# A change to a kernel

A Trainium2 kernel in raw Bass. Each change is traced through the code before it is run; then its result is given, and at the end why.

## The inputs

From the reference program:

~~~python
D_MODEL = 2048
BATCH = 1
SEQ = 256
DEPTH = 1
N_META = 16
GRID_W = 64
Q_BLOCK = 128
HEAD_DIM = 128
MIX_WIDTH = D_MODEL
A_WIDTH = MIX_WIDTH // 2
A_HEADS = A_WIDTH // HEAD_DIM
A_KV_HEADS = 2
A_GROUP = A_HEADS // A_KV_HEADS
B_WIDTH = MIX_WIDTH - A_WIDTH
B_V_DIM = HEAD_DIM
B_QK_DIM = HEAD_DIM // 2
B_HEADS = B_WIDTH // B_V_DIM
ROPE_THETA = 10000.0
NORM_EPS = 1e-6
A_Q_COLS = A_HEADS * HEAD_DIM
A_KV_COLS = A_KV_HEADS * HEAD_DIM
A_GATE_COLS = A_WIDTH
B_QK_COLS = B_HEADS * 2 * B_QK_DIM
B_V_COLS = B_HEADS * B_V_DIM
B_GATE_COLS = B_WIDTH
IN_PROJ_SIZES = (A_Q_COLS, A_KV_COLS, A_KV_COLS, A_GATE_COLS,
                 B_QK_COLS, B_QK_COLS, B_V_COLS, B_GATE_COLS)
IN_PROJ_WIDTH = sum(IN_PROJ_SIZES)
SPLIT_POINTS = tuple(int(c) for c in np.cumsum(IN_PROJ_SIZES)[:-1])
CHUNK = 64
LEFT_CHUNKS = 8
BAND = LEFT_CHUNKS + 1
N_HEADS = 16
HEAD_DIM_2 = 64
ATTN_WIDTH = N_HEADS * HEAD_DIM_2
MAX_REL = 128
POOL_WINDOWS = (2, 4, 8, 16)
EPS = 1e-6
def setup_inputs(seed=0):
    out = dict(first_inputs(seed))
    for name, value in second_inputs(seed + 1).items():
        if name != "x":
            out[name + "_2"] = value
    return out
def setup_inputs(seed=0):
    import zlib
    import numpy as np
    out = dict(_drawn_inputs(seed))
    spreads = {}
    factors = {'q_norm_g': 8.0,
     'k_norm_g': 8.0,
     'lambda_q1': 2.761,
     'lambda_k2': 8.0,
     'subln_g': 3.221,
     'post_norm_g': 3.805,
     'norm_mix_2': 7.481,
     'rel_bias_2': 30.648,
     'pool_scale_2': 8.0,
     'norm_ffn_2': 21.121,
     'norm_final_2': 7.42}
    for name, (base, spread) in spreads.items():
        noise = np.random.default_rng([zlib.crc32(name.encode()), seed]).standard_normal(out[name].shape)
        drawn = base * np.exp(spread * noise) if base else spread * noise
        out[name] = __import__('jax').numpy.asarray(drawn.astype(out[name].dtype))
    for name, factor in factors.items():
        out[name] = (out[name] * factor).astype(out[name].dtype)
    return out
~~~

## The kernel

This version passes the check below. Parts that the changes do not touch are left out, as marked.

~~~python
import numpy as np
import concourse.bass as bass
from concourse import mybir
from concourse.alu_op_type import AluOpType as ALU
F32 = mybir.dt.float32
F32R = mybir.dt.float32r
ACT = mybir.ActivationFunctionType
AX = mybir.AxisListType.X
P = 128
D = 2048
KT = D // P
TOK = 256
TT = TOK // P
# ... lines 14 to 16 left out
CW = 512
# ... lines 18 to 22 left out
SCALE_B = 0.125
# ... lines 24 to 26 left out
FF_CHUNKS = DFF // CW
# ... lines 28 to 36 left out
Q_LOOP = Q_FF + 3
LOOPS = FF_CHUNKS - 2
Q_TAIL = Q_LOOP + 3 * LOOPS
# ... lines 40 to 45 left out
U_TAIL = U_LOOP + 8 * LOOPS
# ... lines 47 to 57 left out
XT_PARTS = ((0, 2), (2, 4), (4, 8), (8, 12), (12, 16))
# ... lines 59 to 69 left out
    return 16 <= n < ITEMS1
GATE_STEPS = ((11, 6), (12, 2), (12, 3))
G_X, G_Y, G_H1, G_POOL, G_ATT, G_MERGED, G_H2, G_FF = 0, 8, 16, 24, 28, 32, 40, 48
# ... lines 73 to 81 stand in the diff
    def __init__(self, engine, sem):
        self.engine, self.sem, self.n = engine, sem, 0
    def step(self, instruction):
        instruction.then_inc(self.sem, 1)
        self.n = self.n + 1
        return self.n
    def after(self, n):
        self.engine.wait_ge(self.sem, n)
def build(nc, t, out):
    from contextlib import ExitStack
    ctx = ExitStack()
    with ctx:
        base = (nc.sbuf_base + 63) // 64 * 64
        top = [base]
        def place(name, shape, dt=F32, at=None):
            size = 4 * int(np.prod(shape[1:]))
            if at is None:
                at = top[0]
                top[0] = at + (size + 31) // 32 * 32
            return nc.alloc_sbuf_tensor_at(name, shape, dt, offset=at)
        raw = place("raw", [P, 4, 4, CW])
        whi = place("whi", [P, 4, 2, CW], F32R)
        wlo = place("wlo", [P, 4, 2, CW], F32R)
        xres = place("xres", [P, TT, D])
        o_ybuf = top[0]
        ybuf = place("ybuf", [P, TT, D])
        o_h = top[0]
        hboth = place("hboth", [P, 2, KT, TOK], F32R)
        hhi, hlo = hboth[:, 0], hboth[:, 1]
# ... lines 111 to 117 left out
        ident, gcol = start_c[:, 0:P], start_c[:, P:P + 56]
# ... lines 119 to 171 left out
        gates = place("gates", [P, KT, TOK], at=o_ybuf)
        gate_now = place("gate_now", [P, 4, TOK], at=o_stg)
        msum = place("msum", [P, 4, TOK], at=o_p)
# ... lines 175 to 180 stand in the diff
        sqj = place("sqj", [P, CW], at=o_ybuf + 8192)
        outb = place("outb", [P, TT, D], at=o_r)
        invc = place("invc", [P, 4, 16], at=o_s + 2048)
        pair = [ctx.enter_context(nc.psum_tensor(f"acc{p}", [P, TT, CW], F32)) for p in range(2)]
        acc = [[pair[p][:, i, :] for i in range(TT)] for p in range(2)]
        sbank = [ctx.enter_context(nc.psum_tensor(f"scores{i}", [P, CW], F32)) for i in range(2)]
        aux = [ctx.enter_context(nc.psum_tensor(f"aux{i}", [P, CW], F32)) for i in range(2)]
# ... lines 188 to 196 left out
        ssy = st[:, 60:68].rearrange("p (i c) -> p i c", c=4)
        rp = st[:, 68:70]
# ... lines 199 to 202 left out
        sso = st[:, 92:100].rearrange("p (i c) -> p i c", c=4)
        r4 = st[:, 100:102]
        def sem(name):
            return ctx.enter_context(nc.semaphore(name))
        raw_in = [sem(f"raw_in{u}") for u in range(4)]
        hi_ready, lo_ready, piece_used = sem("hi_ready"), sem("lo_ready"), sem("piece_used")
        stat_hi, stat_ready = sem("stat_hi"), sem("stat_ready")
        meta_scaled, meta_hi, meta_stat = sem("meta_scaled"), sem("meta_hi"), sem("meta_stat")
        rows_taken = sem("rows_taken")
        aux_ready = sem("aux_ready")
# ... lines 213 to 216 left out
        lam_in, grow_in, poolw_in, gfin_in = sem("lam_in"), sem("grow_in"), sem("poolw_in"), sem("gfin_in")
        bias2_in = sem("bias2_in")
        out_done = sem("out_done")
        squares1, var1, rstd1 = sem("squares1"), sem("var1"), sem("rstd1")
        rope_tables, zeroed, half_set, lam_sums, lam_exp, lam_ready = (
            sem("rope_tables"), sem("zeroed"), sem("half_set"), sem("lam_sums"), sem("lam_exp"), sem("lam_ready"))
        evicted = sem("evicted")
        turned = sem("turned")
        rbc_ready = sem("rbc_ready")
        scores_ready, biased, negmax, exped, probs = sem("scores_ready"), sem("biased"), sem("negmax"), sem("exped"), sem("probs")
        pt_ready, osq, ovar, attended, y_scaled = sem("pt_ready"), sem("osq"), sem("ovar"), sem("attended"), sem("y_scaled")
        alibi_ready, rope_squares, roped = sem("alibi_ready"), sem("rope_squares"), sem("roped")
        qk_taken = sem("qk_taken")
        silu_a, gated = sem("silu_a"), sem("gated")
        ysq, post_scaled, yvar, yrstd, h1_ready, h1sq, h1var, h1rstd = (
            sem("ysq"), sem("post_scaled"), sem("yvar"), sem("yrstd"), sem("h1_ready"), sem("h1sq"), sem("h1var"),
            sem("h1rstd"))
        mask_set, pooled, gate_b, merged_a, merged = (
# ... lines 235 to 246 stand in the diff
        def block_taken(b, half=1):
            return (evicted, EVICTED[b]) if b in EVICTED else (turned, TURNED[b, half])
        def use_taken(n):
            if n < U_MIX:
                blocks = [(b, h) for b in range(Q_MIX) for h in range(2) if use_of(b, h) == n]
                b, half = blocks[-1]
                if Q_WOUT <= b < Q_W2:
                    return post_scaled, b - Q_WOUT + 1
# ... lines 255 to 261 left out
        def late(pe, q, j, transpose_group, aux_bank, aux_used):
# ... lines 263 to 284 left out
        def stat_home(s):
# ... lines 286 to 300 left out
                return ahi[:, k:k + 2, :], alo[:, k:k + 2, :], None
            if s < G_H2:
                k = 2 * (s - G_MERGED)
# ... lines 304 to 313 stand in the diff
        def evict2(act, prev, banks, pieces):
            act.wait_ge(piece_used, pieces)
            if prev == 4:
                act.wait_ge(h1rstd, 1)
            for i in range(TT):
                done = nc.scalar.activation(v2[:, i, (prev - 4) * CW:(prev - 3) * CW], banks[i][:], ACT.Copy, scale=r2[:, i:i + 1])
            done.then_inc(evicted, 1)
        def sigmoid_a(act, c):
            act.wait_ge(turned, TURNED[Q_W2 + 8 + c, "scaled"])
# ... lines 323 to 326 left out
        def branch_sum(dve, c, half, k, done):
            dve.wait_ge(piece_used, 8 * (Q_MIX + 2 * c + 1) + 4 * k + 2 * half + 2)
# ... lines 329 to 336 left out
        def branch_b(dve, chain, c):
# ... lines 338 to 342 left out
            nc.vector.tensor_tensor(y, y, gate_now[:], ALU.add).then_inc(merged, 1)
        @block.tensor
        def _(pe):
            uses = [0]
            free_at = [None, None]
            def aux_bank():
                b = uses[0] % 2
                if free_at[b] is not None:
                    pe.wait_ge(*free_at[b])
                return aux[b]
            def aux_used(name, free):
# ... lines 354 to 359 stand in the diff
                    hi, lo = whi[:, slot, k, :], wlo[:, slot, k, :]
                    for i in range(TT):
                        sh, sl = stat(kt0 + k, i)
                        nc.tensor.matmul(banks[i][:], sh, hi, start=start, stop=False)
                        nc.tensor.matmul(banks[i][:], sh, lo, start=False, stop=False)
                        done = nc.tensor.matmul(banks[i][:], sl, hi, start=False, stop=stop)
                done.then_inc(piece_used, 1)
            def piece_turned(j, banks, hi_of, lo_of, first=None):
                for k in range(2):
                    kt = 2 * j + k
                    if first is not None:
                        pe.wait_ge(*first[k])
                    for c in range(4):
                        o = banks[c // 2][:, c % 2 * TOK:(c % 2 + 1) * TOK]
                        hi, lo = (w[:, j % 4, k, c * P:(c + 1) * P] for w in (whi, wlo))
                        nc.tensor.matmul(o, hi, hi_of[:, kt, 0:TOK], start=kt == 0 and c % 2 == 0, stop=False)
                        nc.tensor.matmul(o, hi, lo_of[:, kt, 0:TOK], start=False, stop=False)
                        done = nc.tensor.matmul(o, lo, hi_of[:, kt, 0:TOK], start=False, stop=kt == KT - 1 and c % 2 == 1)
                done.then_inc(piece_used, 1)
            def piece_halved(j, p):
                for k in range(4):
                    kt = 4 * (j % 4) + k
                    for c in range(2):
                        at = 256 * (k % 2) + c * P
                        hi, lo = (w[:, j % 4, k // 2, at:at + P] for w in (whi, wlo))
# ... lines 385 to 389 left out
            def piece_summed(slot, p, both, kt0, tiles=KT):
                for k in range(4):
                    kt = kt0 + k
                    for c in range(2):
                        at = 256 * (k % 2) + c * P
                        hi, lo = (w[:, slot, k // 2, at:at + P] for w in (whi, wlo))
# ... lines 396 to 436 left out
            def y_stat(kt, i):
                hi, lo = (yhi, ylo) if kt < 8 else (hhi, hlo)
# ... lines 439 to 441 left out
            def transpose_group(s, src, kt):
                bank = aux_bank()
                for k in range(2):
                    for i in range(TT):
                        done = nc.tensor.transpose(bank[:, k * TOK + i * P:k * TOK + (i + 1) * P],
                                                   src[:, i, (kt + k) * P:(kt + k + 1) * P], ident)
                done.then_inc(aux_ready, 1)
                aux_used(("stat", s), (stat_ready, s + 1))
# ... lines 450 to 583 left out
            for c in range(4):
                b = Q_WOUT + c
                for j in range(8):
# ... lines 587 to 589 left out
                            y_group(G_Y + s)
                    if c == 0:
                        pe.wait_ge(stat_ready, G_Y + j + 1)
# ... lines 593 to 606 stand in the diff
                    g = 8 * b + j
                    attention(g)
                    if c == 0 and 1 <= j < 7:
                        h1_chunk(G_H1 + j + 1)
                        transpose_group(G_H1 + j + 1, xres, 2 * (j + 1))
                    if c == 1 and j == 1:
# ... lines 613 to 619 stand in the diff
                        pe.wait_ge(*use_taken(n - 2))
                    pe.wait_ge(lo_ready, g + 1)
# ... lines 622 to 628 stand in the diff
                for half_q in range(2):
                    q = Q_MIX + 2 * c + half_q
                    for j in range(8):
                        g = 8 * q + j
                        late(pe, q, j, transpose_group, aux_bank, aux_used)
# ... lines 634 to 636 left out
                        pe.wait_ge(lo_ready, g + 1)
                        if half_q == 0:
                            piece_summed(g % 4, n % 2, hboth, 4 * (j % 4))
                        else:
                            if c == 0 and j == 0:
                                pe.wait_ge(stat_ready, G_ATT + 4)
# ... lines 643 to 672 left out
            def f_stat(buf):
                return lambda kt, i: (fhi[buf][:, kt, i * P:(i + 1) * P], flo[buf][:, kt, i * P:(i + 1) * P])
            with pe.Fori(0, LOOPS) as i:
# ... lines 676 to 691 left out
                for j in range(8):
                    if j in (0, 4):
                        pe.wait_ge(ff_up_sum, 2 * i + 3 + j // 4)
                    pe.wait_ge(lo_ready, g0 + 16 + j + 1)
                    piece_summed(j % 4, (U_LOOP + j // 4) % 2, hboth, 4 * (j % 4))
            last = FF_CHUNKS - 1
            for j in range(8):
                if j in (0, 4):
                    pe.wait_ge(ff_gate_sum, 2 * last + 1 + j // 4)
                pe.wait_ge(lo_ready, 8 * Q_TAIL + j + 1)
                piece_summed(j % 4, (U_TAIL + j // 4) % 2, hboth, 4 * (j % 4))
            for j in range(8):
                m = j // 2
                if j in (0, 2):
                    pe.wait_ge(ff_up_sum, 2 * last + 1 + m)
                if j in (4, 6):
# ... lines 708 to 721 stand in the diff
                return bass.AP(tensor=ap.tensor, offset=0, ap=[[0, P], [1, n]])
            def quad(q, srcs):
                for u in range(4):
                    sp.wait_ge(lo_ready, 8 * (q - 1) + 2 * u + 2)
                    sp.dma_start(raw[:, u], srcs[u].rearrange("(k p) n -> p k n", p=P)).then_inc(raw_in[u], 16)
            def halved_block(q, w, c0):
                for u in range(4):
                    sp.wait_ge(lo_ready, 8 * (q - 1) + 2 * u + 2)
# ... lines 730 to 732 left out
            def branch_block(q, ws, c0):
                for u in range(4):
                    sp.wait_ge(lo_ready, 8 * (q - 1) + 2 * u + 2)
# ... lines 736 to 743 left out
            first = [w.rearrange("(k p) n -> p k n", p=P) for w in column_block(w1, W1[0][2] * CW)]
            def x_part(c):
                lo, hi = XT_PARTS[c]
# ... lines 747 to 765 left out
            for q in range(1, Q_WOUT):
                c0 = W1[q][2] * CW
# ... lines 768 to 773 left out
            for c in range(12):
# ... lines 775 to 778 left out
                if c == 1:
                    sp.wait_ge(stat_ready, G_Y + 8)
                    sp.dma_start(invc[:], t["invc_t"]).then_inc(poolw_in, 16)
                    sp.dma_start(poolw[:], t["pool_w_2"][0].rearrange("g (k p) e -> p (g k) e", p=P)).then_inc(poolw_in, 16)
# ... lines 783 to 790 left out
            sp.wait_ge(merged, 4)
            sp.dma_start(gfin[:], rows(t["norm_final_2"], D)).then_inc(gfin_in, 16)
            with sp.Fori(0, LOOPS) as i:
                quad(Q_LOOP + 3 * i, row_block(wdn, i * CW))
                halved_block(Q_LOOP + 1 + 3 * i, wgu, DFF + (i + 1) * CW)
                halved_block(Q_LOOP + 2 + 3 * i, wgu, (i + 2) * CW)
# ... lines 797 to 808 stand in the diff
            def split(q, j):
                g = 8 * q + j
                if isinstance(g, int) and g == 0:
                    act.wait_ge(first_in, 16)
                    nc.scalar.activation(whi[:, 0, 0], raw[:, 0, 0], ACT.Copy).then_inc(first_hi, 1)
                    nc.scalar.activation(whi[:, 0, 1], raw[:, 0, 1], ACT.Copy).then_inc(hi_ready, 1)
                    return
                if isinstance(g, int) and g == 1:
# ... lines 817 to 822 stand in the diff
            def stat_group(s):
                hi, _, g = stat_home(s)
# ... lines 825 to 830 stand in the diff
                    for k in range(2):
                        done = nc.scalar.activation(hi[:, k, :], xt[:, 2 * s + k, :], ACT.Copy, scale=gcol[:, g + k:g + k + 1])
                    done.then_inc(stat_hi, 1)
                    return
                act.wait_ge(aux_ready, use["stat", s])
                bank = aux[(use["stat", s] - 1) % 2]
                if g is None:
                    nc.scalar.activation(hi, bank[:], ACT.Copy).then_inc(stat_hi, 1)
                else:
                    nc.scalar.activation(hi[:, 0, :], bank[:, 0:TOK], ACT.Copy, scale=gcol[:, g:g + 1])
                    nc.scalar.activation(hi[:, 1, :], bank[:, TOK:CW], ACT.Copy, scale=gcol[:, g + 1:g + 2]).then_inc(stat_hi, 1)
            def attention_early(g):
                n = item_at(g, 7, 6)
                if n is not None:
                    for i in range(2 if is_a(n) else 1):
                        act.wait_ge(aux_ready, use["pt", n, i])
# ... lines 847 to 854 left out
                if n is not None and is_b(n):
                    act.wait_ge(aux_ready, use["o", n])
                    nc.scalar.activation(junk2[:], aux[(use["o", n] - 1) % 2][:, 0:HD], ACT.Square,
                                         accum_out=sm[:, n, 4:5]).then_inc(osq, 1)
            def attention(g):
                b, a = item_at(g, 4, 3), item_at(g, 3)
                n = a if a is not None and is_a(a) else b if b is not None and not is_a(b) else None
                if n is not None:
                    act.wait_ge(negmax, n + 1)
                    for i in range(2):
                        keys = KEYS if n < ITEMS1 else P * (i + 1)
                        e = pslot(n)[:, i, 0:keys]
                        done = nc.scalar.activation(e, sbank[i][:, 0:KEYS] if is_a(n) else e, ACT.Exp,
                                                    bias=sm[:, n, i:i + 1], scale=SCALE_A if is_a(n) else 1.0,
                                                    accum_out=sm[:, n, 2 + i:3 + i])
# ... lines 870 to 877 left out
            def block1_side(b, j):
                prev = b - 1
                if j == 2 and prev in EVICTED:
# ... lines 881 to 889 left out
                    for i in range(TT):
                        done = nc.scalar.activation(dst[:, i, :], acc[use_of(prev) % 2][i][:], ACT.Silu if what == "gb" else ACT.Copy,
                                                    scale=ss[:, i:i + 1])
# ... lines 893 to 943 left out
            for b in range(Q_WOUT):
                for j in range(8):
# ... lines 946 to 961 left out
                    if b == 1 and j < 2:
                        act.wait_ge(xres_in, 16)
                        nc.scalar.activation((vb, qta)[j][:].rearrange("p a b -> p (a b)")[:, 0:D], xres[:, j, :], ACT.Square,
                                             accum_out=ss[:, j:j + 1]).then_inc(squares1, 1)
# ... lines 966 to 984 left out
            for c in range(4):
                b = Q_WOUT + c
                for j in range(8):
# ... lines 988 to 1000 left out
                    if c and j == 2:
                        y_squares(act, b - 1)
# ... lines 1003 to 1012 stand in the diff
                        stat_group(G_H1 + 7)
                    if c == 0 and j > 2:
                        stat_group(G_H1 + j - 1)
                        if j >= 4:
                            k = j - 4
                            for i in range(TT):
                                act.wait_ge(h1_ready, TT * (k + 1) + i + 1)
                                done = nc.scalar.activation(tmp[:, 0, :], xres[:, i, k * CW:(k + 1) * CW], ACT.Square,
                                                            accum_out=ssx[:, i, k:k + 1])
                                chain.after(chain.step(done)) if (i, k) != (TT - 1, 3) else done.then_inc(h1sq, 1)
                    attention(8 * b + j)
                    prev = c - 1
                    if c in (1, 2) and j == 3:
                        act.wait_ge(h1_ready, 10)
# ... lines 1027 to 1104 left out
            last = FF_CHUNKS - 1
            for j in range(8):
                split(Q_TAIL, j)
                if j == 4:
                    gate_silu(last)
            for j in range(8):
                split(Q_TAIL + 1, j)
                if j == 4:
# ... lines 1113 to 1134 stand in the diff
            def split(q, j):
                g = 8 * q + j
                if isinstance(g, int) and g == 0:
                    for k, (half_hi, half_lo) in enumerate(((first_hi, first_lo), (hi_ready, lo_ready))):
                        dve.wait_ge(half_hi, 1)
# ... lines 1140 to 1152 stand in the diff
                        done = nc.vector.scalar_tensor_tensor(lo[:, k, :], xt[:, 2 * s + k, :], gcol[:, g + k:g + k + 1],
                                                              hi[:, k, :].bitcast(F32), ALU.mult, ALU.subtract)
                    done.then_inc(stat_ready, 1)
                    return
                bank = aux[(use["stat", s] - 1) % 2]
                if g is None:
                    nc.vector.tensor_tensor(lo, bank[:], hi.bitcast(F32), ALU.subtract).then_inc(stat_ready, 1)
                else:
                    nc.vector.scalar_tensor_tensor(lo[:, 0, :], bank[:, 0:TOK], gcol[:, g:g + 1], hi[:, 0, :].bitcast(F32),
                                                   ALU.mult, ALU.subtract)
                    nc.vector.scalar_tensor_tensor(lo[:, 1, :], bank[:, TOK:CW], gcol[:, g + 1:g + 2], hi[:, 1, :].bitcast(F32),
                                                   ALU.mult, ALU.subtract).then_inc(stat_ready, 1)
# ... lines 1165 to 1300 left out
            for b in range(Q_WOUT):
                for j in range(8):
# ... lines 1303 to 1336 left out
                    if b == 1 and j == 1:
                        dve.wait_ge(squares1, 3)
                        chain.after(chain.step(nc.vector.tensor_scalar(ss[:, 0:2], ss[:, 0:2], 1.0 / D, EPS, ALU.mult, ALU.add)))
                        nc.vector.tensor_scalar(ss[0:META, 2:3], ss[0:META, 2:3], 1.0 / D, EPS, ALU.mult, ALU.add).then_inc(var1, 1)
                    if b == 2 and j == 1:
                        dve.wait_ge(lam_exp, 1)
                        chain.after(chain.step(nc.vector.tensor_tensor(lam, lsum[:, 0:1], lsum[:, 1:2], ALU.subtract)))
                        nc.vector.tensor_scalar(lam, lam, LAMBDA_INIT, None, ALU.add).then_inc(lam_ready, 1)
# ... lines 1345 to 1347 left out
            def post_scale(b):
                c = b - Q_WOUT
                if c == 0:
                    dve.wait_ge(grow_in, 16)
                    dve.wait_ge(stat_ready, G_Y + 8)
                cs = slice(c * CW, (c + 1) * CW)
# ... lines 1354 to 1362 stand in the diff
                chain.after(chain.step(nc.vector.reduce_sum(dst, src, AX)))
                nc.vector.tensor_scalar(dst, dst, 1.0 / D, EPS, ALU.mult, ALU.add).then_inc(sem_out, 1)
            for c in range(4):
                b = Q_WOUT + c
                for j in range(8):
# ... lines 1368 to 1376 left out
                    if c == 0 and j == 7:
                        stat_group(G_Y + 6)
# ... lines 1379 to 1387 stand in the diff
                h = c % 2 * 4 if c < 8 else 4 * (c - 8)
                dst, scale = ((q2t, SCALE_B), (k2t, 1.0), None, (ut, 1.0))[c // 2] if c < 8 else (gates, 1.0)
                return dst[:, h:h + 4, :], scale
            def summed2(c, j):
# ... lines 1392 to 1395 left out
                if j == 3 and Q_W2 + c - 1 in SUMMED:
                    dst, scale = home2(c - 1)
                    take_scaled(Q_W2 + c - 1, dst, rbc2[:], scale)
# ... lines 1399 to 1412 stand in the diff
                    if c == 0 and j > 2:
                        stat_group(G_H1 + j - 1)
                        if j in (3, 5):
                            h1_chunk((j + 1) // 2 * CW, (j + 3) // 2 * CW)
                    if c == 1 and j == 0:
                        stat_group(G_H1 + 7)
                    if c == 1 and j == 0:
                        total(ssx, r2, h1var, h1sq, 1)
# ... lines 1421 to 1461 left out
            def h2_add(c):
                dve.wait_ge(piece_used, 8 * (Q_WO2 + c) + 8)
                x = xres[:, :, c * CW:(c + 1) * CW]
                nc.vector.tensor_tensor(x, pair[(U_WO2 + c) % 2][:], x, ALU.add).then_inc(h2_added, 1)
            def first_gate(pieces):
                dve.wait_ge(piece_used, pieces)
# ... lines 1468 to 1470 left out
            def half_sum(dst, use, half, pieces, done):
                dve.wait_ge(piece_used, pieces)
                add_halves(dst[:, 2 * half:2 * half + 2, :], use % 2).then_inc(done, 1)
# ... lines 1474 to 1478 left out
                dve.wait_ge(ff_gate, i + 1)
                nc.vector.tensor_tensor(fprod[:], fprod[:], fgate[:], ALU.mult).then_inc(ff_up, 1)
# ... lines 1481 to 1495 stand in the diff
                    split(q, j)
                    if c == 0 and j in (0, 2):
# ... lines 1498 to 1531 left out
            with dve.Fori(0, LOOPS) as i:
# ... lines 1533 to 1542 left out
                for j in range(8):
# ... lines 1544 to 1547 left out
                    if j == 6:
                        dve.wait_ge(stat_ready, G_FF + i + 1)
                        half_sum(fprod, U_LOOP + 4, 0, 8 * q0 + 12, ff_up_sum)
                for j in range(8):
# ... lines 1552 to 1556 left out
                    if j == 5:
                        ff_stat(i + 1, 0)
                    if j == 6:
# ... lines 1560 to 1579 stand in the diff
                    half_sum(fgate, U_TAIL - 1, 1, 8 * Q_TAIL, ff_gate_sum)
                if j == 3:
                    gate_out(last)
                if j == 6:
                    dve.wait_ge(stat_ready, G_FF + last)
                    half_sum(fprod, U_TAIL, 0, 8 * Q_TAIL + 4, ff_up_sum)
            for j in range(8):
# ... lines 1587 to 1591 left out
                if j in (4, 6):
                    m = (j - 4) // 2
                    down_add(m, (U_TAIL + m) % 2, 8 * (Q_TAIL + 1) + 2 * m + 2)
                if j == 5:
                    ff_stat(last, 1)
            for j in range(8):
                split(Q_TAIL + 2, j)
# ... lines 1599 to 1618 stand in the diff
            def rsqrt(v):
                shape = v.shape[1]
                return nc.gpsimd.tensor_tensor(v, v, half[0:v.shape[0], 0:shape], ALU.pow)
# ... lines 1622 to 1645 left out
            def block1(g):
# ... lines 1647 to 1662 left out
                if b == 1:
                    if j == 0:
                        pool.wait_ge(var1, 1)
                        chain.after(chain.step(rsqrt(ss[:, 0:2])))
                        rsqrt(ss[0:META, 2:3]).then_inc(rstd1, 1)
# ... lines 1668 to 1671 left out
                        rotate(2, stgm[:, 0:256], META, 2, (6, 9))
                if b and W1[b - 1][0] == "qa" and j in (3, 4):
                    rotate(3 + 2 * (b - 8) + j - 3, stg[:, j - 3, :], P, 4, (j - 3, 2 + j - 3))
# ... lines 1675 to 1682 stand in the diff
            for w in range(4):
                pool.wait_ge(turned, TURNED[Q_W2 + 6 + w // 2, 'scaled'])
                u = ut[:, 2 * w:2 * w + 2, :]
# ... lines 1686 to 1697 left out
                s1 = chain.step(nc.gpsimd.tensor_tensor(src[:, :, 0:16], src[:, :, 0:16],
                                                        dims(invc[:, w, :], [0, 2], [1, 16]), ALU.mult))
                s2 = chain.step(nc.gpsimd.tensor_scalar(src[:, :, 16:TOK], src[:, :, 16:TOK], 1.0 / win, None, ALU.mult))
                chain.after(s2)
                nc.gpsimd.tensor_tensor(u, src, u, ALU.subtract).then_inc(pooled, 1)
            pool.wait_ge(h2var, 1)
            rsqrt(r3).then_inc(h2rstd, 1)
# ... lines 1705 to 1712 stand in the diff
    real = np.arange(TOK)
    row = np.concatenate([real // 64, np.zeros(META)]).astype(f)
    col = np.concatenate([real % 64, np.zeros(META)]).astype(f)
# ... lines 1716 to 1749 left out
~~~

## The check

Each version is built for the chip and then run in the instruction-level simulator with its race detector on. The run must end, and the outputs must be finite and agree with the reference within bounds. A version can fail by a data race, a semaphore race, a deadlock, NaN or inf, wrong values, a read of memory that it has not written, or a refusal by the build. The simulator fills memory that was never written with NaN and refuses most reads of bytes that still belong to an earlier tile.

## Change 1, to the kernel above

~~~diff
--- before.py
+++ after.py
@@ -73,9 +73,8 @@
 LATE = {26: G_POOL, 27: G_POOL + 2, 28: G_ATT, 29: G_ATT + 2}
 LATE.update({31 + 2 * c: G_MERGED + 2 * c for c in range(4)})
 LATE.update({Q_WO2 + 1 + c: G_H2 + 2 * c for c in range(4)})
-OUT_V = ((0, 0), (0, 1), (0, 2), (0, 3), (1, 0))
-OUT_S = ((1, 1), (1, 2), (1, 3))
-OUT_ORDER = (("V", 0), ("S", 0), ("V", 1), ("V", 2), ("S", 1), ("V", 3), ("V", 4), ("S", 2))
+OUT_V = ((0, 1), (0, 1))
+OUT_S = ((2, 3), (2, 3))
 def dims(ap, *free):
     return bass.AP(tensor=ap.tensor, offset=ap.offset, ap=[list(ap.ap[0])] + [list(f) for f in free])
 class Chain:
@@ -175,6 +174,8 @@
         fhi = [place(f"fhi{i}", [P, 4, TOK], F32R, at=o_r + 49152 + 8192 * i) for i in range(2)]
         flo = [place(f"flo{i}", [P, 4, TOK], F32R, at=o_r + 53248 + 8192 * i) for i in range(2)]
         gfin = place("gfin", [P, D], at=o_r + 32768)
+        late_hi = place("late_hi", [P, 4, 2, CW], F32R, at=o_h)
+        late_lo = place("late_lo", [P, 4, 2, CW], F32R, at=o_h + 16384)
         fgate = place("fgate", [P, 4, TOK], at=o_ybuf)
         fprod = place("fprod", [P, 4, TOK], at=o_ybuf + 4096)
         rbc3 = place("rbc3", [P, TOK], at=o_ybuf + 10240)
@@ -235,12 +236,14 @@
             sem("mask_set"), sem("pooled"), sem("gate_b"), sem("merged_a"), sem("merged"))
         gate_a, gate_b_out = sem("gate_a"), sem("gate_b_out")
         gate_b_sum, a_sum, b_sum = sem("gate_b_sum"), sem("a_sum"), sem("b_sum")
+        y_tile0, h1_first_hi, h1_first_lo = sem("y_tile0"), sem("h1_first_hi"), sem("h1_first_lo")
+        tile_done = sem("tile_done")
         h2_added, h2sq, h2var, h2rstd = sem("h2_added"), sem("h2sq"), sem("h2var"), sem("h2rstd")
         ff_out, ff_silu, ff_gate, ff_up = sem("ff_out"), sem("ff_silu"), sem("ff_gate"), sem("ff_up")
         ff_gate_sum, ff_up_sum = sem("ff_gate_sum"), sem("ff_up_sum")
-        down_added, half_added = sem("down_added"), sem("half_added")
+        down_added = sem("down_added")
         last_sq, last_var, last_rstd, out_ready = sem("last_sq"), sem("last_var"), sem("last_rstd"), sem("out_ready")
-        out_gained, out_last = sem("out_gained"), sem("out_last")
+        out_gained, out_act = sem("out_gained"), sem("out_act")
         dve_steps, pool_steps, act_steps = sem("dve_steps"), sem("pool_steps"), sem("act_steps")
         block = ctx.enter_context(nc.Block())
         use = {}
@@ -304,10 +307,16 @@
                 return mhi[:, k:k + 2, :], mlo[:, k:k + 2, :], None
             k = 2 * (s - G_H2)
             return hhi[:, k:k + 2, :], hlo[:, k:k + 2, :], 32 + k
-        def y_squares(act, b):
-            act.wait_ge(piece_used, 8 * b + 8)
+        last_banks = [[aux[0], aux[1], sbank[0], sbank[1]], [acc[0][0], acc[0][1], acc[1][0], acc[1][1]]]
+        def late_slot(w, late, j):
+            return late[:, j] if j < 4 else w[:, j - 4]
+        def y_squares(act, b, tiles=range(TT)):
             c = b - Q_WOUT
-            for i in range(TT):
+            for i in tiles:
+                if c == 3 and i == 0:
+                    act.wait_ge(y_tile0, 1)
+                else:
+                    act.wait_ge(piece_used, 8 * b + 8)
                 if c or i:
                     act.wait_ge(ysq, TT * c + i)
                 nc.scalar.activation(tmp[:, 0, :], acc[use_of(b) % 2][i][:], ACT.Square, accum_out=ssy[:, i, c:c + 1]).then_inc(ysq, 1)
@@ -354,6 +363,19 @@
                 free_at[uses[0] % 2] = free
                 use[name] = uses[0] + 1
                 uses[0] += 1
+            def pieces_by_tile(banks, stat, slots, kt0):
+                for i in range(TT):
+                    for n, slot in enumerate(slots):
+                        for k in range(2):
+                            hi, lo = whi[:, slot, k, :], wlo[:, slot, k, :]
+                            sh, sl = stat(kt0 + 2 * n + k, i)
+                            nc.tensor.matmul(banks[i][:], sh, hi, start=False, stop=False)
+                            nc.tensor.matmul(banks[i][:], sh, lo, start=False, stop=False)
+                            done = nc.tensor.matmul(banks[i][:], sl, hi, start=False, stop=n == len(slots) - 1 and k == 1)
+                        if i == 1:
+                            done.then_inc(piece_used, 1)
+                    if i == 0:
+                        done.then_inc(y_tile0, 1)
             def piece(slot, first, last, banks, stat, kt0):
                 for k in range(2):
                     start, stop = first and k == 0, last and k == 1
@@ -593,14 +615,28 @@
                     n = use_of(b)
                     if j == 0:
                         pe.wait_ge(*use_taken(n - 2))
+                    if c == 3 and j == 6:
+                        pe.wait_ge(lo_ready, g + 2)
+                        pieces_by_tile(acc[n % 2], y_stat, (g % 4, (g + 1) % 4), 12)
+                        break
                     pe.wait_ge(lo_ready, g + 1)
                     piece(g % 4, j == 0, j == 7, acc[n % 2], y_stat, 2 * j)
             def h1_chunk(s):
                 k = s - G_H1
-                pe.wait_ge(h1_ready, 2 * (k + 1 if k < 2 else k // 2 + 2))
-            for s in range(G_H1, G_H1 + 2):
-                h1_chunk(s)
-                transpose_group(s, xres, 2 * (s - G_H1))
+                pe.wait_ge(h1_ready, 2 * (k // 2 + 2))
+            banks = []
+            for i in range(TT):
+                for k in range(2):
+                    if i == 0:
+                        banks.append(aux_bank())
+                        aux_used(("stat", G_H1 + k), (stat_ready, G_H1 + k + 1))
+                    pe.wait_ge(h1_ready, 2 * i + k + 1)
+                    for m in range(2):
+                        kt = 2 * k + m
+                        done = nc.tensor.transpose(banks[k][:, m * TOK + i * P:m * TOK + (i + 1) * P],
+                                                   xres[:, i, kt * P:(kt + 1) * P], ident)
+                    if i == 1:
+                        done.then_inc(aux_ready, 1)
             for c in range(12):
                 b = Q_W2 + c
                 for j in range(8):
@@ -613,7 +649,7 @@
                         pe.wait_ge(h1rstd, 1)
                         broadcast_r(r2, "rbc2")
                     late(pe, b, j, transpose_group, aux_bank, aux_used)
-                    if c == 0:
+                    if c == 0 and j:
                         pe.wait_ge(stat_ready, G_H1 + j + 1)
                     n = use_of(b, j // 4)
                     if j == 0 or j == 4 and b in SUMMED:
@@ -622,7 +658,7 @@
                     if b in SUMMED:
                         piece_summed(g % 4, n % 2, hboth, 4 * (j % 4))
                     elif c == 0:
-                        piece_turned(j, acc[n % 2], hhi, hlo)
+                        piece_turned(j, acc[n % 2], hhi, hlo, first=((h1_first_lo, 1), (stat_ready, G_H1 + 1)) if j == 0 else None)
                     else:
                         piece(g % 4, j == 0, j == 7, acc[n % 2], h_stat, 2 * j)
             for c in range(4):
@@ -708,14 +744,22 @@
                     pe.wait_ge(down_added, 4 * (last - 1) + m - 1)
                 pe.wait_ge(lo_ready, 8 * (Q_TAIL + 1) + j + 1)
                 piece(j % 4, j % 2 == 0, j % 2 == 1, acc[(U_TAIL + m) % 2], f_stat(0), 2 * (j % 2))
-            for j in range(8):
-                m = j // 2
-                if j == 0:
-                    pe.wait_ge(stat_ready, G_FF + last + 1)
-                if j % 2 == 0:
-                    pe.wait_ge(down_added, 4 * last + m - 1)
-                pe.wait_ge(lo_ready, 8 * (Q_TAIL + 2) + j + 1)
-                piece(j % 4, j % 2 == 0, j % 2 == 1, acc[(U_TAIL + m) % 2], f_stat(1), 2 * (j % 2))
+            pe.wait_ge(stat_ready, G_FF + last + 1)
+            for i in range(TT):
+                if i:
+                    pe.wait_ge(down_added, 4 * last)
+                for j in range(8):
+                    if i == 0:
+                        pe.wait_ge(lo_ready, 8 * (Q_TAIL + 2) + j + 1)
+                    o = last_banks[i][j // 2]
+                    for k in range(2):
+                        hi, lo = late_slot(whi, late_hi, j)[:, k, :], late_slot(wlo, late_lo, j)[:, k, :]
+                        sh, sl = f_stat(1)(2 * (j % 2) + k, i)
+                        nc.tensor.matmul(o[:], sh, hi, start=j % 2 == 0 and k == 0, stop=False)
+                        nc.tensor.matmul(o[:], sh, lo, start=False, stop=False)
+                        done = nc.tensor.matmul(o[:], sl, hi, start=False, stop=j % 2 == 1 and k == 1)
+                    if j % 2 == 1:
+                        done.then_inc(tile_done, 1)
         @block.sync
         def _(sp):
             def rows(ap, n):
@@ -797,12 +841,12 @@
             halved_block(Q_TAIL, wgu, DFF + 10 * CW)
             quad(Q_TAIL + 1, row_block(wdn, 9 * CW))
             quad(Q_TAIL + 2, row_block(wdn, 10 * CW))
-            for scaled, n in OUT_ORDER:
-                i, c = (OUT_V if scaled == "V" else OUT_S)[n]
-                cs = slice(c * CW, (c + 1) * CW)
-                sp.wait_ge(out_ready if scaled == "V" else out_last, n + 1)
-                sp.dma_start(out[0, i * P:(i + 1) * P, cs], outb[:, i, cs]).then_inc(out_done, 16)
-            sp.wait_ge(out_done, 16 * len(OUT_ORDER))
+            for i in range(TT):
+                for c in OUT_V[i]:
+                    cs = slice(c * CW, (c + 1) * CW)
+                    sp.wait_ge(out_ready, len(OUT_V[0]) * i + c + 1)
+                    sp.dma_start(out[0, i * P:(i + 1) * P, cs], outb[:, i, cs]).then_inc(out_done, 16)
+            sp.wait_ge(out_done, 16 * 4 * TT)
         @block.scalar
         def _(act):
             chain = Chain(act, act_steps)
@@ -817,6 +861,10 @@
                     act.wait_ge(raw_in[0], 16)
                 if j % 2 == 0:
                     act.wait_ge(raw_in[j // 2], 16 * (q + 1))
+                if isinstance(q, int) and q == Q_TAIL + 2:
+                    act.wait_ge(piece_used, 8 * (Q_TAIL + 1) + (0 if j < 4 else j + 1))
+                    nc.scalar.activation(late_slot(whi, late_hi, j), raw[:, j // 2, 2 * (j % 2):2 * (j % 2) + 2, :], ACT.Copy).then_inc(hi_ready, 1)
+                    return
                 if not isinstance(g, int) or g >= 4:
                     act.wait_ge(piece_used, g - 3)
                 nc.scalar.activation(whi[:, j % 4], raw[:, j // 2, 2 * (j % 2):2 * (j % 2) + 2, :], ACT.Copy).then_inc(hi_ready, 1)
@@ -825,6 +873,13 @@
                 if G_MERGED <= s < G_H2:
                     act.wait_ge(merged, (s - G_MERGED) // 2 + 1)
                     nc.scalar.activation(hi, gates[:, 2 * (s - G_MERGED):2 * (s - G_MERGED) + 2, :], ACT.Copy).then_inc(stat_hi, 1)
+                    return
+                if s == G_H1:
+                    act.wait_ge(aux_ready, use["stat", s])
+                    bank = aux[(use["stat", s] - 1) % 2]
+                    for k in range(2):
+                        nc.scalar.activation(hi[:, k, :], bank[:, k * TOK:(k + 1) * TOK], ACT.Copy,
+                                             scale=gcol[:, g + k:g + k + 1]).then_inc((h1_first_hi, stat_hi)[k], 1)
                     return
                 if s < G_Y:
                     act.wait_ge(x_in[XT_PART[s]], 16)
@@ -1003,10 +1058,11 @@
             for c in range(12):
                 b = Q_W2 + c
                 for j in range(8):
+                    if c == 0 and j == 2:
+                        y_squares(act, b - 1)
                     split(b, j)
                     attention_early(8 * b + j)
                     if c == 0 and j == 2:
-                        y_squares(act, b - 1)
                         stat_group(G_H1)
                         stat_group(G_H1 + 1)
                     if c == 1 and j == 0:
@@ -1113,22 +1169,21 @@
                     ff_stat(last, 1)
             for j in range(8):
                 split(Q_TAIL + 2, j)
-            for k in range(4):
-                for i in range(TT):
-                    if (i, k) == (0, 3):
-                        act.wait_ge(half_added, 1)
-                    else:
-                        act.wait_ge(down_added, 4 * last + k + 1)
-                    done = nc.scalar.activation(sqj[:], xres[:, i, k * CW:(k + 1) * CW], ACT.Square, accum_out=sso[:, i, k:k + 1])
-                    if (i, k) == (TT - 1, 3):
+            for i in range(TT):
+                for m in range(4):
+                    act.wait_ge(down_added, 4 * (last + 1) + 4 * i + m + 1)
+                    done = nc.scalar.activation(sqj[:], xres[:, i, m * CW:(m + 1) * CW], ACT.Square, accum_out=sso[:, i, m:m + 1])
+                    if m == 3:
                         done.then_inc(last_sq, 1)
                     else:
                         chain.after(chain.step(done))
-            act.wait_ge(last_rstd, 1)
-            act.wait_ge(out_gained, 1)
-            for i, c in OUT_S:
-                o = outb[:, i, c * CW:(c + 1) * CW]
-                nc.scalar.activation(o, o, ACT.Copy, scale=r4[:, i:i + 1]).then_inc(out_last, 1)
+                act.wait_ge(last_rstd, i + 1)
+                act.wait_ge(out_gained, 4 * i + 4)
+                for n, c in enumerate(OUT_S[i]):
+                    o = outb[:, i, c * CW:(c + 1) * CW]
+                    nc.scalar.activation(o, o, ACT.Copy, scale=r4[:, i:i + 1]).then_inc(out_act, 1)
+                    act.wait_ge(out_act, 2 * i + n + 1)
+                    act.dma_start(out[0, i * P:(i + 1) * P, c * CW:(c + 1) * CW], o).then_inc(out_done, 16)
         @block.vector
         def _(dve):
             chain = Chain(dve, dve_steps)
@@ -1140,13 +1195,25 @@
                         nc.vector.tensor_tensor(wlo[:, 0, k], raw[:, 0, k], whi[:, 0, k].bitcast(F32), ALU.subtract).then_inc(half_lo, 1)
                     return
                 dve.wait_ge(hi_ready, g + 1)
+                if isinstance(q, int) and q == Q_TAIL + 2:
+                    nc.vector.tensor_tensor(late_slot(wlo, late_lo, j), raw[:, j // 2, 2 * (j % 2):2 * (j % 2) + 2, :],
+                                            late_slot(whi, late_hi, j).bitcast(F32), ALU.subtract).then_inc(lo_ready, 1)
+                    return
                 nc.vector.tensor_tensor(wlo[:, j % 4], raw[:, j // 2, 2 * (j % 2):2 * (j % 2) + 2, :],
                                         whi[:, j % 4].bitcast(F32), ALU.subtract).then_inc(lo_ready, 1)
             def stat_group(s):
                 hi, lo, g = stat_home(s)
-                dve.wait_ge(stat_hi, s + 1)
+                if s != G_H1:
+                    dve.wait_ge(stat_hi, s + 1)
                 if G_MERGED <= s < G_H2:
                     nc.vector.tensor_tensor(lo, gates[:, 2 * (s - G_MERGED):2 * (s - G_MERGED) + 2, :], hi.bitcast(F32), ALU.subtract).then_inc(stat_ready, 1)
+                    return
+                if s == G_H1:
+                    bank = aux[(use["stat", s] - 1) % 2]
+                    for k in range(2):
+                        dve.wait_ge(*((h1_first_hi, 1), (stat_hi, s + 1))[k])
+                        nc.vector.scalar_tensor_tensor(lo[:, k, :], bank[:, k * TOK:(k + 1) * TOK], gcol[:, g + k:g + k + 1],
+                                                       hi[:, k, :].bitcast(F32), ALU.mult, ALU.subtract).then_inc((h1_first_lo, stat_ready)[k], 1)
                     return
                 if s < G_Y:
                     for k in range(2):
@@ -1354,9 +1421,6 @@
                 for i in range(TT):
                     dve.wait_ge(ysq, TT * c + i + 1)
                     done = nc.vector.tensor_tensor(ybuf[:, i, cs], acc[use_of(b) % 2][i][:], grow[:, cs], ALU.mult)
-                    if c == 3 and i == 0:
-                        chain.step(done)
-                        total(ssy, rp, yvar, ysq, 8)
                 done.then_inc(post_scaled, 1)
             def total(src, dst, sem_out, sq, n):
                 dve.wait_ge(sq, n)
@@ -1379,9 +1443,9 @@
                         stat_group(G_Y + 7)
                     if c and j == 2:
                         post_scale(b - 1)
-            def h1_chunk(c0, c1):
+            def h1_chunk(c0, c1, tiles=range(TT)):
                 cs = slice(c0, c1)
-                for i in range(TT):
+                for i in tiles:
                     x = xres[:, i, cs]
                     nc.vector.scalar_tensor_tensor(x, ybuf[:, i, cs], rp[:, i:i + 1], x, ALU.mult, ALU.add).then_inc(h1_ready, 1)
             def home2(c):
@@ -1399,14 +1463,18 @@
             for c in range(12):
                 b = Q_W2 + c
                 for j in range(8):
+                    if c == 0 and j == 2:
+                        dve.wait_ge(post_scaled, 3)
+                        for i in range(TT):
+                            total(ssy[:, i, :], rp[:, i:i + 1], yvar, ysq, 7 + i)
+                            dve.wait_ge(yrstd, i + 1)
+                            h1_chunk(0, CW // 2, (i,))
+                            h1_chunk(CW // 2, CW, (i,))
+                        post_scale(b - 1)
+                        dve.wait_ge(post_scaled, 4)
                     split(b, j)
                     attention_early(8 * b + j)
                     if c == 0 and j == 2:
-                        post_scale(b - 1)
-                        dve.wait_ge(post_scaled, 4)
-                        dve.wait_ge(yrstd, 1)
-                        h1_chunk(0, CW // 2)
-                        h1_chunk(CW // 2, CW)
                         stat_group(G_H1)
                         stat_group(G_H1 + 1)
                         h1_chunk(CW, 2 * CW)
@@ -1481,15 +1549,10 @@
             def ff_stat(i, buf):
                 dve.wait_ge(stat_hi, G_FF + i + 1)
                 nc.vector.tensor_tensor(flo[buf][:], fprod[:], fhi[buf][:].bitcast(F32), ALU.subtract).then_inc(stat_ready, 1)
-            def down_add(m, par, piece, final=False):
+            def down_add(m, par, piece):
                 dve.wait_ge(piece_used, piece)
-                if not final:
-                    x = xres[:, :, m * CW:(m + 1) * CW]
-                    nc.vector.tensor_tensor(x, pair[par][:], x, ALU.add).then_inc(down_added, 1)
-                    return
-                for i in range(TT):
-                    x = xres[:, i, m * CW:(m + 1) * CW]
-                    nc.vector.tensor_tensor(x, acc[par][i], x, ALU.add).then_inc((half_added, down_added)[i], 1)
+                x = xres[:, :, m * CW:(m + 1) * CW]
+                nc.vector.tensor_tensor(x, pair[par][:], x, ALU.add).then_inc(down_added, 1)
             for c in range(4):
                 q = Q_WO2 + c
                 for j in range(8):
@@ -1560,20 +1623,20 @@
                         dve.wait_ge(ff_up, i + 2)
                         half_sum(fgate, U_LOOP + 6, 0, 8 * q0 + 20, ff_gate_sum)
             last = FF_CHUNKS - 1
-            gained = [0]
-            def times_gain(m):
+            def last_add(i, m):
                 cs = slice(m * CW, (m + 1) * CW)
-                dve.wait_ge(down_added, 4 * last + m + 1)
-                if m == 0:
-                    dve.wait_ge(gfin_in, 16)
-                for i in range(TT):
-                    if (m, i) == (3, 1):
-                        total(sso, r4, last_var, last_sq, 1)
-                    done = nc.vector.tensor_tensor(outb[:, i, cs], xres[:, i, cs], gfin[:, cs], ALU.mult)
-                    if m == 3 and i == TT - 1:
-                        done.then_inc(out_gained, 1)
-                    else:
-                        gained[0] = chain.step(done)
+                dve.wait_ge(tile_done, 4 * i + m + 1)
+                x = xres[:, i, cs]
+                nc.vector.tensor_tensor(x, last_banks[i][m][:], x, ALU.add).then_inc(down_added, 1)
+                dve.wait_ge(down_added, 4 * (last + 1) + 4 * i + m + 1)
+                nc.vector.tensor_tensor(outb[:, i, cs], x, gfin[:, cs], ALU.mult).then_inc(out_gained, 1)
+            def finish_tile(i):
+                total(sso[:, i, :], r4[:, i:i + 1], last_var, last_sq, i + 1)
+                dve.wait_ge(last_rstd, i + 1)
+                dve.wait_ge(out_gained, 4 * i + 4)
+                for c in OUT_V[i]:
+                    o = outb[:, i, c * CW:(c + 1) * CW]
+                    nc.vector.tensor_scalar(o, o, r4[:, i:i + 1], None, ALU.mult).then_inc(out_ready, 1)
             for j in range(8):
                 split(Q_TAIL, j)
                 if j == 2:
@@ -1599,20 +1662,11 @@
                 if j in (0, 2):
                     m = 2 + j // 2
                     down_add(m, (U_TAIL + m) % 2, 8 * (Q_TAIL + 1) + 2 * m + 2)
-                if j in (4, 6):
-                    m = (j - 4) // 2
-                    down_add(m, (U_TAIL + m) % 2, 8 * (Q_TAIL + 2) + 2 * m + 2)
-                    times_gain(m)
-            down_add(2, U_TAIL % 2, 8 * (Q_TAIL + 2) + 6)
-            times_gain(2)
-            down_add(3, (U_TAIL + 1) % 2, 8 * (Q_TAIL + 2) + 8, final=True)
-            times_gain(3)
-            dve.wait_ge(last_rstd, 1)
-            chain.after(gained[0])
-            dve.wait_ge(out_gained, 1)
-            for i, c in OUT_V:
-                o = outb[:, i, c * CW:(c + 1) * CW]
-                nc.vector.tensor_scalar(o, o, r4[:, i:i + 1], None, ALU.mult).then_inc(out_ready, 1)
+            dve.wait_ge(gfin_in, 16)
+            for i in range(TT):
+                for m in range(4):
+                    last_add(i, m)
+                finish_tile(i)
         @block.gpsimd
         def _(pool):
             chain = Chain(pool, pool_steps)
@@ -1675,8 +1729,9 @@
             pool.wait_ge(half_set, 1)
             for g in range(8 * Q_WOUT):
                 block1(g)
-            pool.wait_ge(yvar, 1)
-            rsqrt(rp).then_inc(yrstd, 1)
+            for i in range(TT):
+                pool.wait_ge(yvar, i + 1)
+                rsqrt(rp[:, i:i + 1]).then_inc(yrstd, 1)
             pool.wait_ge(h1var, 1)
             rsqrt(r2).then_inc(h1rstd, 1)
             pool.wait_ge(poolw_in, 32)
@@ -1705,8 +1760,9 @@
             with pool.Fori(0, FF_CHUNKS) as i:
                 pool.wait_ge(ff_silu, i + 1)
                 nc.gpsimd.tensor_tensor(fgate[:], fgate[:], dims(rbc3[:], [0, 4], [1, TOK]), ALU.mult).then_inc(ff_gate, 1)
-            pool.wait_ge(last_var, 1)
-            rsqrt(r4).then_inc(last_rstd, 1)
+            for i in range(TT):
+                pool.wait_ge(last_var, i + 1)
+                rsqrt(r4[:, i:i + 1]).then_inc(last_rstd, 1)
 def tables():
     f = np.float32
     inv_freq = (np.float64(10000.0) ** (-np.arange(0, 64, 2) / 64.0)).astype(f)
~~~

### Trace

1. The hunks, in order.
- OUT_V/OUT_S become per-tile column lists; OUT_ORDER goes.
- late_hi and late_lo are placed at o_h and o_h+16384, over hboth.
- Semaphores y_tile0, h1_first_hi, h1_first_lo, tile_done and out_act are added; half_added and out_last go.
- last_banks, late_slot and a y_squares with tiles are added.
- PE: pieces_by_tile serves c == 3, j == 6, 7. The H1 transposes are interleaved by tile, piece_turned gets `first=`, and the last down projection runs tile by tile on aux, sbank and acc.
- SP: output DMAs from OUT_V. ACT: late splits, the G_H1 halves, y_squares moved, the final squares and its own output DMAs.
- DVE: late splits, G_H1 halves, per-tile total and h1_chunk, down_add without final, last_add and finish_tile.
- Pool: rsqrt per tile for rp and r4.

2. pieces_by_tile. Does it cover the same products? For c=3, j=0..5 go through `piece`. At j=6 the slots are (g%4, (g+1)%4) = (2, 3) with kt0=12, so kt = 12, 13 and then 14, 15. Tile 0 raises y_tile0 after its last matmul. Tile 1 raises piece_used after each slot, and tile 0 has already finished with both slots. The count ends at 8b+8, and start=False continues the groups opened at j=0. The `break` skips j=7; lines 587 to 589 are left out, and the visible part has nothing else at c == 3.

3. The y statistics. ACT waits y_tile0 and reads tile 0's bank while PE writes tile 1's bank; pair is [P, 2, 512] fp32, two banks of 2 KiB. ysq 7 marks tile 0's four sums complete and ysq 8 marks tile 1's. DVE `total(ssy[:, i, :], rp[:, i:i + 1], yvar, ysq, 7 + i)` raises yvar to 1, then 2, and Pool answers with yrstd 1, then 2. The columns differ, so those accesses do not overlap.

4. h1_ready. DVE order is now tile 0 left half (1), tile 0 right half (2), tile 1 left (3), tile 1 right (4). PE waits 2*i+k+1: (0,0) is 1, (0,1) is 2, (1,0) is 3, (1,1) is 4. Each matches. Later chunks give 6, 8 and 10, and `2 * (k // 2 + 2)` for k=2 is 6. ACT's TT*(k+1)+i+1 for k=0 is 3 and 4, enough. aux_ready rises for k=0 and then k=1, which agrees with the order of `use`.

5. Can this stretch hang? ACT splits (Q_W2, 0) and (Q_W2, 1) need piece counts 8Q_W2-3 and 8Q_W2-2, reached by j=5 of the previous block. ACT then runs y_squares before split 2, and DVE likewise runs its totals before its own split 2. PE's pieces_by_tile needs only the previous block's lo_ready. No cycle.

6. G_H1 halves. ACT k=0 reads bank[:, 0:256] and raises h1_first_hi; ACT k=1 then reads bank[:, 256:512]. DVE waits h1_first_hi 1 and reads bank[:, 0:256]. Does anything order DVE's k=0 read with ACT's k=1 read? No. Both lie in one 2 KiB bank and the same quadrants. The Trainium skill's PSUM page says two engines on one bank and quadrant collide, reads against reads included. Whether the simulator's detector flags two reads at disjoint columns is not shown by the printed code. This stays a possible B, depending on timing.

7. Late slots. Split j<4 of Q_TAIL+2 waits piece_used 8(Q_TAIL+1), after the last piece_summed that reads hboth. 4*2*512*4 = 16384 bytes each, so the two exactly fill hboth's 32768. Split j=4 writes slot 0 after 8(Q_TAIL+1)+5, the piece that last used slot 0; j=7 waits +8. DVE follows through hi_ready. The overlays are ordered.

8. Last down projection, counted. SP issues row_block(wdn, i*CW) in the loop, then 9*CW at Q_TAIL+1 and 10*CW at Q_TAIL+2. So LOOPS = 9, FF_CHUNKS = 11 and last = 10. The loop's chunks 0..8 give 36 increments of down_added. This agrees with PE's wait in Q_TAIL+1, `4 * (last - 1) + m - 1`, where m=2 waits 37, one add past 36. Chunk 9 adds four (m=0, 1 in Q_TAIL+1; m=2, 3 at j=0, 2 of Q_TAIL+2). Total 40 = 4*last. PE's new `pe.wait_ge(down_added, 4 * last)` before reusing acc for tile 1 is 40 and matches.

9. The new DVE tail: last_add(0, 0). It waits tile_done 1, which PE gives after j=1 on aux[0]. The add raises down_added to 41. The next line is `dve.wait_ge(down_added, 4 * (last + 1) + 4 * i + m + 1)` = 44+0+0+1 = 45. Who else could raise it from 41 to 45? The printed incrementers are down_add and last_add, both on DVE. All down_add calls precede, and last_add(0, 1) sits behind this wait. The value stays at 41 and DVE never passes.

10. Could the count before the tail be 44 instead, through a left-out line? The old version's ACT waited `4 * last + k + 1` = 41 before squaring final column block k=0, and the old DVE tail waited the same in times_gain. With 44 already there, those waits would have ordered nothing and ACT's square would have raced DVE's add, yet that version passed with the detector on. The old final chunk's PE wait of 4*last+m-1 also counts from 40. The base is 40, so the new constant is four too high.

11. What else stops? ACT's first final square waits the same 45, so last_sq stays 0. Pool waits last_var 1, never raised. SP waits out_ready 1, never raised. PE can finish tile 0 and tile 1, since 40 is met. Four engines remain blocked.

12. The remaining places. Output counts: 2 DMAs per tile from SP and 2 from ACT, 8 in all, and the final wait 16*4*TT = 128 matches. out_ready 2*i+c+1 gives 1, 2, 3, 4. out_act 2*i+n+1 gives 1..4. These would be consistent if reached. The last_banks groups each own a bank, with start on their first matmul.

13. Weighing. The self-wait at 45 with 41 available occurs on every schedule and cannot be met. The shared aux bank read in step 6 comes earlier in time, but depends on overlap and on read-against-read detection. Forecast: the run reaches the tail and hangs there with DVE waiting on its own down_added; a bank conflict is the second possibility.

Verdict before the run: it deadlocks (chance of passing: 4 in 100).

### Result

The version failed with a data race.

~~~text
PsumBankConflict: PSUM bank conflict (core 0): DVE READ(aux1) and the earlier Activation READ(aux1) both use PSUM bank 7, partitions 0-31, and nothing orders them: the earlier instruction is Activation instruction #365 and engine DVE is only synchronized with Activation instructions through #364.
Prior Instruction I-9195 : ACT Activation out=[dt.float32r@hboth_54_set+256:[[8192, 128], [1, 256]]] in=[dt.float32@aux1_set+256:[[512, 128], [1, 256]], 0, dt.float32@start_c_58_set+145:[[184, 128], [1, 1]], 0] func=ActivationFunctionType.Copy  update:S[stat_hi]++1
Current Instruction I-11052 : DVE TensorScalarPtr wait:S[h1_first_hi]>=1 out=[dt.float32r@hboth_54_set+4096:[[8192, 128], [1, 256]]] in=[dt.float32@aux1_set:[[512, 128], [1, 256]], dt.float32@start_c_58_set+144:[[184, 128], [1, 1]], dt.float32@hboth_54_set:[[8192, 128], [1, 256]]] op0=AluOpType.mult reverse0=False op1=AluOpType.subtract reverse1=False apply_transpose=False is_tensor_scalar_addr=False is_scalar_tensor_tensor=True is_tensor_tensor_scan=False negate_second_output=False  update:S[h1_first_lo]++1
~~~

## Trying a fix

Steps 6 and 9 found both faults. Step 6: the Activation read of aux1+256 raises stat_hi as #365; DVE's aux1 read waits only h1_first_hi, so is ordered through #364. Waiting stat_hi before DVE's first read supplies the missing order while h1_first_lo still releases PE early. Step 9's constant, 44 where 40 is reached, stands in last_add and ACT's squares; both need 4 * last.

~~~diff
--- before.py
+++ after.py
@@ -1172,5 +1172,5 @@
             for i in range(TT):
                 for m in range(4):
-                    act.wait_ge(down_added, 4 * (last + 1) + 4 * i + m + 1)
+                    act.wait_ge(down_added, 4 * last + 4 * i + m + 1)
                     done = nc.scalar.activation(sqj[:], xres[:, i, m * CW:(m + 1) * CW], ACT.Square, accum_out=sso[:, i, m:m + 1])
                     if m == 3:
@@ -1212,5 +1212,5 @@
                     bank = aux[(use["stat", s] - 1) % 2]
                     for k in range(2):
-                        dve.wait_ge(*((h1_first_hi, 1), (stat_hi, s + 1))[k])
+                        dve.wait_ge(stat_hi, s + 1)
                         nc.vector.scalar_tensor_tensor(lo[:, k, :], bank[:, k * TOK:(k + 1) * TOK], gcol[:, g + k:g + k + 1],
                                                        hi[:, k, :].bitcast(F32), ALU.mult, ALU.subtract).then_inc((h1_first_lo, stat_ready)[k], 1)
@@ -1629,5 +1629,5 @@
                 x = xres[:, i, cs]
                 nc.vector.tensor_tensor(x, last_banks[i][m][:], x, ALU.add).then_inc(down_added, 1)
-                dve.wait_ge(down_added, 4 * (last + 1) + 4 * i + m + 1)
+                dve.wait_ge(down_added, 4 * last + 4 * i + m + 1)
                 nc.vector.tensor_tensor(outb[:, i, cs], x, gfin[:, cs], ALU.mult).then_inc(out_gained, 1)
             def finish_tile(i):
~~~

DVE now reads the G_H1 bank only after both ACT reads, and ACT never waits for that DVE step, so no cycle appears. The tail waits become 41 to 48, each met by the add just before it, and ACT's squares follow the same adds. The remaining risk is a fault the early stop hid: the late slots over hboth, the reused aux and sbank banks, or a left-out line. The printed orderings there look complete, so a pass is likely. Chance of passing: 80 in 100.

The patched version passed the check.

The pass confirms that the three edits suffice together; none was tested alone, and the patched version was not run on a chip. The patch cures both faults. The try's words "ACT never waits for that DVE step" hold only up to ACT's two `G_H1` reads: ACT's split for `b` = `Q_W2`, `j` = 4 waits for the `piece_used` of a piece that PE starts behind `h1_first_lo`. That wait stands after both reads, so there is still no cycle. It gives up DVE's start on the first `G_H1` half while ACT reads the second, but keeps the two-step release of PE through `h1_first_lo` and `stat_ready`. `h1_first_hi` is still raised and no printed line waits for it, so it could be removed.

## Why change 1 failed

Accesses by two engines to one PSUM bank and quadrant have to be ordered, reads against reads included; the Trainium skill's PSUM page and the simulator's check agree on this. Before the change, DVE waited `stat_hi`, `s + 1`, which the second of ACT's two reads raises, so both were done.

The second fault breaks another rule: a wait can be met only by increments that do not themselves stand behind it.

A chip could be harmed by the bank conflict too. The page measures ScalarE reads against VectorE reads, disjoint columns included: an error status and mostly wrong data when the accesses overlap. Here DVE's wait on `h1_first_hi` can be met before ACT's next read is done, so overlap is possible.

The trace in hindsight. Step 6 found the exact pair and the rule, then left it as "a possible B, depending on timing", because it did not settle whether the detector flags two reads at disjoint columns. The check asks for an ordering, and the code has none at k=0. The missing order is therefore certain on every schedule, and the pair is met long before the tail.

Step 13 then ranked the later hang above it. That put first a fault that the run never reached.

The count in steps 8 to 10 holds, although the loop's 36 adds stand in left-out lines and were inferred from the printed waits. The failing run stopped earlier, so the hang itself was not seen. The patched version counts both waits from `4 * last` and runs to the end, which agrees with a base of 40: a higher base would have left the waits without order, and a lower one would have left them unmet.

To carry over. When a change splits a two-half PSUM handoff so that a second engine starts after the first half, check whether both halves share a 2 KiB bank and quadrant; two reads by different engines with no order between them already count as a conflict. Rank such a pair by where it stands in the run, ahead of any later hang.
